# A change to a kernel

A Trainium2 kernel in Tile for eight cores. Each change is traced through the code before it is run; then its result is given, and at the end why.

## The inputs

From the reference program:

~~~python
D_MODEL = 1024
BATCH = 1
SEQ = 1024
DEPTH = 1
HEAD_DIM = 64
DSA_HEADS = 8
DIFF_HEADS = 4
DIFF_DIM = 64
IDX_HEADS = 8
IDX_DIM = 64
TOPK_MAX = 256
D_FF = 4 * D_MODEL
ROPE_THETA = 10000.0
EPS = 1e-6
Q_BLOCK = 128
NEG = -1e30
DSA_W = DSA_HEADS * HEAD_DIM
DIFF_W = DIFF_HEADS * 2 * DIFF_DIM
MIX_W = DSA_W + DIFF_W
IN_SIZES = (DSA_W, DSA_W, DSA_W,
            IDX_HEADS * IDX_DIM, IDX_DIM, IDX_HEADS,
            DIFF_W, DIFF_W, DIFF_W)
IN_COLS = int(sum(IN_SIZES))
SPLIT_POINTS = tuple(int(v) for v in np.cumsum(IN_SIZES)[:-1])
kernel_name = "hybrid_dsa_diffattn_sandwich_block"
f32 = jnp.float32
_drawn_inputs = setup_float32
def setup_float32(seed: int = 0) -> dict:
    key = jax.random.key(0)
    ks = jax.random.split(key, 16)
    nrm = jax.random.normal
    x = nrm(ks[0], (BATCH, SEQ, D_MODEL), f32)
    w_in = nrm(ks[1], (DEPTH, D_MODEL, IN_COLS), f32) * D_MODEL ** -0.5
    w_out = nrm(ks[2], (DEPTH, MIX_W, D_MODEL), f32) * MIX_W ** -0.5
    w_up = nrm(ks[3], (DEPTH, D_MODEL, D_FF), f32) * D_MODEL ** -0.5
    w_down = nrm(ks[4], (DEPTH, D_FF, D_MODEL), f32) * D_FF ** -0.5
    g_pre_mix = 1.0 + 0.02 * nrm(ks[5], (DEPTH, D_MODEL), f32)
    g_post_mix = 1.0 + 0.02 * nrm(ks[6], (DEPTH, D_MODEL), f32)
    g_pre_mlp = 1.0 + 0.02 * nrm(ks[7], (DEPTH, D_MODEL), f32)
    g_post_mlp = 1.0 + 0.02 * nrm(ks[8], (DEPTH, D_MODEL), f32)
    g_diff_sub = 1.0 + 0.02 * nrm(ks[9], (DEPTH, 2 * DIFF_DIM), f32)
    lambda_q1 = 0.1 * nrm(ks[10], (DEPTH, DIFF_DIM), f32)
    lambda_k1 = 0.1 * nrm(ks[11], (DEPTH, DIFF_DIM), f32)
    lambda_q2 = 0.1 * nrm(ks[12], (DEPTH, DIFF_DIM), f32)
    lambda_k2 = 0.1 * nrm(ks[13], (DEPTH, DIFF_DIM), f32)
    return {"x": x, "w_in": w_in, "w_out": w_out, "w_up": w_up, "w_down": w_down,
            "g_pre_mix": g_pre_mix, "g_post_mix": g_post_mix,
            "g_pre_mlp": g_pre_mlp, "g_post_mlp": g_post_mlp,
            "g_diff_sub": g_diff_sub,
            "lambda_q1": lambda_q1, "lambda_k1": lambda_k1,
            "lambda_q2": lambda_q2, "lambda_k2": lambda_k2}
def setup_float32(seed=0):
    import zlib
    import numpy as np
    out = dict(_drawn_inputs(seed))
    spreads = {}
    factors = {'g_post_mix': 3.651,
     'g_pre_mlp': 13.243,
     'g_post_mlp': 19.133,
     'g_diff_sub': 3.414,
     'lambda_q1': 8.0,
     'lambda_q2': 2.841}
    for name, (base, spread) in spreads.items():
        noise = np.random.default_rng([zlib.crc32(name.encode()), seed]).standard_normal(out[name].shape)
        drawn = base * np.exp(spread * noise) if base else spread * noise
        out[name] = __import__('jax').numpy.asarray(drawn.astype(out[name].dtype))
    for name, factor in factors.items():
        out[name] = (out[name] * factor).astype(out[name].dtype)
    return out
def setup_inputs():
    return {k: jnp.asarray(v).astype(jnp.bfloat16) for k, v in setup_float32(0).items()}
~~~

## The kernel

This version passes the check below. Parts that the changes do not touch are left out, as marked.

~~~python
import math
import ml_dtypes
import numpy as np
import concourse.bass as bass
import concourse.tile as tile
from concourse import mybir
BF = mybir.dt.bfloat16
F32 = mybir.dt.float32
F16 = mybir.dt.float16
ALU = mybir.AluOpType
ACTF = mybir.ActivationFunctionType
AX = mybir.AxisListType
S = 1024
D = 1024
OQA, OKA, OVA, OQI, OKI, OWI, OQD, OKD, OVD = 0, 512, 1024, 1536, 2048, 2112, 2120, 2632, 3144
TOPK = 256
NROUND = 13
SAFE = (60.0 * 8.0) ** 2
EPS = 1e-6
BIGM = 1e30
BIGC = 30000.0
GROUPS = [list(range(8))]
def input_shard_spec():
    return {}
def _consts():
    bf = ml_dtypes.bfloat16
    inv = 1.0 / (10000.0 ** (np.arange(0, 64, 2, dtype=np.float32) / 64))
    ang = np.arange(S, dtype=np.float32)[:, None] * inv[None, :]
    cos, sin = np.cos(ang), np.sin(ang)
    cs = np.stack([np.tile(cos, (1, 4)), np.tile(sin, (1, 4))], 1)
    csn = np.concatenate([cos, cos, -sin, sin], 1)
    rot = np.zeros((128, 128), np.float32)
    for b in range(2):
        for d in range(32):
            rot[64 * b + d, 64 * b + d + 32] = -1.0
            rot[64 * b + d + 32, 64 * b + d] = 1.0
    pos = np.arange(128)[None, :] * 8 + np.arange(8)[:, None]
    caus = np.where(np.arange(S)[None, None, :] <= pos[:, :, None], 0.0, -BIGC)
    cs_k = cs.reshape(8, 128, 2, 128).transpose(1, 0, 2, 3)
    cs_o = csn.reshape(128, 8, 128).transpose(1, 0, 2)
    idn = np.stack([np.eye(128), rot.T], 1)
    c = {"csk": cs_k, "cso": cs_o, "caus": caus, "idn": idn}
    return {k: np.ascontiguousarray(v).astype(bf) for k, v in c.items()}
def kernel(tc: tile.TileContext, ins: dict, outs: list) -> None:
    nc = tc.nc
    out = outs[0]
    C = {k: nc.inline_tensor(v, name=k + "_const") for k, v in _consts().items()}
    pid = nc.partition_id()
    x = ins["x"][0]
    w_in = ins["w_in"][0].rearrange("(k p) c -> p k c", p=128)
    w_out = ins["w_out"][0].rearrange("(k p) c -> p k c", p=128)
    w_up = ins["w_up"][0].rearrange("(k p) c -> p k c", p=128)
    w_down = ins["w_down"][0].rearrange("(k p) c -> p k c", p=128)
    ld = nc.sync.dma_start
    lda = nc.scalar.dma_start
    ldp = nc.gpsimd.dma_start
    V, A, P, G = nc.vector, nc.scalar, nc.tensor, nc.gpsimd
    from contextlib import ExitStack
    es = ExitStack()
    with es:
        cst = es.enter_context(tc.sbuf_pool(name="cst", bufs=1))
        big = es.enter_context(tc.sbuf_pool(name="big", bufs=1))
        ps = es.enter_context(tc.psum_pool(name="ps", bufs=1))
        KB = 1024
        def T(name, shape, dt, kb):
            return big.tile(shape, dt, name=name, offset=int(kb * KB))
        def psA(name, dt=F32, n=1024):
            return ps.tile([128, n], dt, name=name, tag="A", bufs=2)
        def after(inst, prev):
            tc.add_manual_dep(inst.ins, prev.ins.name, mybir.DependencyInfo(mybir.DependencyClass.NoSync, mybir.DependencyReason.DATA), reason="order")
        def psB(name, dt=F32, n=512):
            return ps.tile([128, n], dt, name=name, tag="B", bufs=4)
        idn = cst.tile([128, 2, 128], BF, name="idn")
        ld(out=idn[:], in_=C["idn"][:])
        ident, rotT = idn[:, 0, :], idn[:, 1, :]
        g2 = cst.tile([17, 128], BF, name="g2")
        lda(out=g2[0:8, :], in_=ins["g_pre_mix"][0].rearrange("(k p) -> k p", p=128))
        lda(out=g2[8:16, :], in_=ins["g_pre_mlp"][0].rearrange("(k p) -> k p", p=128))
        lda(out=g2[16:17, :], in_=ins["g_diff_sub"][0:1, :])
        xs = [T(f"x{t}", [128, D], BF, 2 * t) for t in range(8)]
        for t in range(8):
            ld(out=xs[t][:], in_=x[128 * t : 128 * t + 128, :])
        wkv = T("wkv", [128, 8, 256], BF, 42)
        for j, off in enumerate((OKA, OKD)):
            ld(out=wkv[:, :, 64 * j : 64 * j + 64], in_=w_in[:, :, bass.ds(pid * 64 + off, 64)])
        csk = T("csk", [128, 8, 2, 128], BF, 64)
        ld(out=csk[:], in_=C["csk"][:])
        widx = T("widx", [128, 8, 584], BF, 32)
        ld(out=widx[:], in_=w_in[:, :, OQI : OQI + 584])
        xo = cst.tile([128, D], BF, name="xo")
        ld(out=xo[:], in_=x.rearrange("(i r) d -> i r d", r=8)[:, bass.ds(pid, 1), :])
        cson = cst.tile([128, 128], BF, name="cson")
        ld(out=cson[:], in_=C["cso"][bass.ds(pid, 1), :, :])
        for j, off in enumerate((OVA, OVD)):
            ld(out=wkv[:, :, 128 + 64 * j : 192 + 64 * j], in_=w_in[:, :, bass.ds(pid * 64 + off, 64)])
        caus = cst.tile([128, S], BF, name="caus")
        ld(out=caus[:], in_=C["caus"][bass.ds(pid, 1), :, :])
        wqs = []
        for a, off in enumerate((OQA, OQD)):
            w = T(f"wq{a}", [128, 8, 512], BF, 112 + 8 * a)
            ld(out=w[:], in_=w_in[:, :, off : off + 512])
            wqs.append(w)
        ones = cst.tile([128, 128], BF, name="ones")
        V.memset(ones[:], 1.0)
        mhalf = cst.tile([128, 8], F32, name="mhalf")
        V.memset(mhalf[:], -0.5)
        def rsqrt(dst, ms):
            G.tensor_tensor(out=dst, in0=ms, in1=mhalf[:, 0 : ms.shape[-1]], op=ALU.pow)
        def rsqrt_eps(dst, ms):
            V.tensor_scalar(out=ms, in0=ms, scalar1=EPS, scalar2=None, op0=ALU.add)
            rsqrt(dst, ms)
        jks = []
        def mean_sq(dst, src, n, w=None):
            w = w or src.shape[-1]
            jk = T(f"junk{len(jks)}", [128, w], BF, 82)
            jks.append(jk)
            return A.activation(out=jk[:], in_=src, func=ACTF.Square, scale=float(n) ** -0.5, accum_out=dst)
        pe_order = ExitStack()
        pe_order.enter_context(tc.manual_schedule(engines={mybir.EngineType.PE}))
        def warm(n):
            pw_ = psB("warm")
            for _ in range(n):
                P.matmul(pw_[:], lhsT=ones[:], rhs=xo[:, 0:512], start=True, stop=True)
        pw0 = psB("warm0")
        for _ in range(44):
            P.matmul(pw0[:, 0:128], lhsT=ones[:], rhs=ones[:], start=True, stop=True)
        pg = psB("pg", BF)
        P.transpose(out=pg[:, 0:17], in_=g2[:], identity=ident[0:17, 0:17])
        gT = cst.tile([128, 17], F32, name="gT")
        V.tensor_copy(out=gT[:], in_=pg[:, 0:17])
        ssk = cst.tile([128, 8], F32, name="ssk")
        rk = cst.tile([128, 8], F32, name="rk")
        hT = T("hT", [128, 8, S], BF, 16)
        csr = T("csr", [128, 2, S], BF, 84)
        def xt(hf, ks):
            for k in ks:
                pt = psA("pt", BF, 512) if k % 4 == 3 else psB("pt", BF)
                for j in range(4):
                    P.transpose(out=pt[:, 128 * j : 128 * j + 128], in_=xs[4 * hf + j][:, 128 * k : 128 * k + 128], identity=ident)
                dst = hT[:, k, 512 * hf : 512 * hf + 512]
                V.tensor_scalar(out=dst, in0=pt[:], scalar1=gT[:, k : k + 1], scalar2=None, op0=ALU.mult)
        for hf in range(2):
            for j in range(4):
                mean_sq(ssk[:, 4 * hf + j : 4 * hf + j + 1], xs[4 * hf + j][:], D)
            rsqrt_eps(rk[:, 4 * hf : 4 * hf + 4], ssk[:, 4 * hf : 4 * hf + 4])
        csr_act = [None, None]
        def csr_half(hf):
            dr = T(f"dr{hf}", [128, 4, 128], BF, 92 + hf)
            for j in range(4):
                V.tensor_scalar(out=dr[:, j, :], in0=ident, scalar1=rk[:, 4 * hf + j : 4 * hf + j + 1], scalar2=None, op0=ALU.mult)
            pc = psA("pc")
            for a in range(2):
                for j in range(4):
                    P.matmul(pc[:, 512 * a + 128 * j : 512 * a + 128 * j + 128], lhsT=csk[:, 4 * hf + j, a, :], rhs=dr[:, j, :], start=True, stop=True)
            csr_act[hf] = A.activation(out=csr[:, :, 512 * hf : 512 * hf + 512], in_=pc[:].rearrange("p (a s) -> p a s", a=2), func=ACTF.Copy)
        rix = [0]
        def rope_t(dst, raw_ps, hf):
            i = rix[0] % 3
            rix[0] += 1
            raw = T(f"raw{rix[0]}", [128, 512], BF, 70.5 + 3 * i)
            t1 = T(f"rt1{rix[0]}", [128, 512], BF, 71.5 + 3 * i)
            t2 = T(f"rt2{rix[0]}", [128, 512], BF, 72.5 + 3 * i)
            sl = slice(512 * hf, 512 * hf + 512)
            A.activation(out=raw[:], in_=raw_ps, func=ACTF.Copy)
            def finish():
                rp = psB("rot")
                P.matmul(rp[:], lhsT=rotT, rhs=raw[:], start=True, stop=True)
                V.tensor_tensor(out=t1[:], in0=raw[:], in1=csr[:, 0, sl], op=ALU.mult)
                V.tensor_tensor(out=t2[:], in0=rp[:], in1=csr[:, 1, sl], op=ALU.mult)
                V.tensor_tensor(out=dst, in0=t1[:], in1=t2[:], op=ALU.add)
            return finish
        def gather(dst, src):
            with tc.collective(replica_groups=GROUPS, shared_outs=[dst[:]], sems=1) as cc:
                (recv,) = cc.sems
                inc = cc.remote_dma_broadcast_einops(dst[:], src[:], remote_sem=recv, repeat="R p f -> S p R f")
                cc.wait_inc(recv, inc, acquire=[dst[:]])
        VW = 1042
# ... lines 178 to 180 left out
        vm = T("vm", [128, VW], BF, 68)
        kiT = T("kiT", [128, S], BF, 80)
        wkd = T("wkd", [128, 8, 2, 64], BF, 46)
        def kproj(hf):
            pk = psB("pk")[:]
            for k in range(8):
                P.matmul(pk, lhsT=wkv[:, k, 0:128], rhs=hT[:, k, 512 * hf : 512 * hf + 512], start=(k == 0), stop=(k == 7))
            return rope_t(km[:, 512 * hf : 512 * hf + 512], pk, hf)
        def kiproj(hf):
            pk = psB("pki")[:]
            for k in range(8):
                P.matmul(pk, lhsT=wkd[:, k, :, :].rearrange("p a c -> p (a c)"), rhs=hT[:, k, 512 * hf : 512 * hf + 512], start=(k == 0), stop=(k == 7))
            return rope_t(kiT[:, 512 * hf : 512 * hf + 512], pk, hf)
        vmv = vm[:, 0:1040].rearrange("p (t a d) -> p t a d", t=8, a=2)
        G.memset(vm[:], 1.0)
        def vproj(t):
            for k in range(8):
                P.matmul(pvs[t][:, 128 * (t % 4) : 128 * (t % 4) + 128], lhsT=hT[:, k, 128 * t : 128 * t + 128], rhs=wkv[:, k, 128:256], start=(k == 0), stop=(k == 7))
        def vstore(t):
            A.activation(out=vmv[:, t, :, 0:64], in_=pvs[t][:, 128 * (t % 4) : 128 * (t % 4) + 128].rearrange("p (a d) -> p a d", a=2), func=ACTF.Copy, scale=rk[:, t : t + 1])
        xt(0, range(8))
        xt(1, range(5))
        fk0 = kproj(0)
        xt(1, range(5, 8))
        csr_half(0)
        fk1 = kproj(1)
        fk0()
        hTo = cst.tile([128, 8, 128], BF, name="hTo")
        for kk in range(2):
            pt = psB("pto", BF)
            for j in range(4):
                c = 512 * kk + 128 * j
                P.transpose(out=pt[:, 128 * j : 128 * j + 128], in_=xo[:, c : c + 128], identity=ident)
            V.tensor_tensor(
                out=hTo[:, 4 * kk : 4 * kk + 4, :],
                in0=pt[:].rearrange("p (j s) -> p j s", j=4),
                in1=gT[:, 4 * kk : 4 * kk + 4].unsqueeze(2).to_broadcast([128, 4, 128]),
                op=ALU.mult,
            )
        csr_half(1)
        fk1()
        gather(kvK, km)
        ksq = T("ksq", [128, S], BF, 53)
        A.activation(out=ksq[:], in_=km[:], func=ACTF.Square)
        sso = cst.tile([128, 1], F32, name="sso")
        after(mean_sq(sso[:], xo[:], D), csr_act[0])
        rso = cst.tile([128, 1], F32, name="rso")
        rsqrt_eps(rso[:], sso[:])
        dro = cst.tile([128, 128], BF, name="dro")
        G.tensor_scalar(out=dro[:], in0=ident, scalar1=rso[:], scalar2=None, op0=ALU.mult)
        def rope_n(dst, raw_ps, nm, kb, E=V):
            raw = T("rn" + nm, [128, 8, 64], BF, kb)
            t1 = T("rn1" + nm, [128, 8, 64], BF, kb + 1)
            t2 = T("rn2" + nm, [128, 8, 64], BF, kb + 2)
            A.activation(out=raw[:].rearrange("p h d -> p (h d)"), in_=raw_ps, func=ACTF.Copy, scale=rso[:])
            E.tensor_tensor(out=t1[:], in0=raw[:], in1=cson[:, 0:64].unsqueeze(1).to_broadcast([128, 8, 64]), op=ALU.mult)
            for b in range(2):
                E.tensor_tensor(
                    out=t2[:, :, 32 * b : 32 * b + 32],
                    in0=raw[:, :, 32 - 32 * b : 64 - 32 * b],
                    in1=cson[:, 64 + 32 * b : 96 + 32 * b].unsqueeze(1).to_broadcast([128, 8, 32]),
                    op=ALU.mult,
                )
            return E.tensor_tensor(out=dst, in0=t1[:], in1=t2[:], op=ALU.add)
        pq = psB("pqi")
        for k in range(8):
            P.matmul(pq[:], lhsT=hTo[:, k, :], rhs=widx[:, k, 0:512], start=(k == 0), stop=(k == 7))
        qin = T("qin", [128, 8, 64], BF, 55)
        rope_n(qin[:], pq[:], "i", 56)
        pw = psB("pw")
        for k in range(8):
            P.matmul(pw[:, 0:8], lhsT=hTo[:, k, :], rhs=widx[:, k, 576:584], start=(k == 0), stop=(k == 7))
        wix = cst.tile([128, 8], F32, name="wix")
        V.tensor_copy(out=wix[:], in_=pw[:, 0:8])
        dgw = cst.tile([128, 8, 128], BF, name="dgw")
        for h in range(8):
            if h < 4:
                A.activation(out=dgw[:, h, :], in_=ident, func=ACTF.Copy, scale=wix[:, h : h + 1])
            else:
                G.tensor_scalar(out=dgw[:, h, :], in0=ident, scalar1=wix[:, h : h + 1], scalar2=None, op0=ALU.mult)
        wkd_copy = G.tensor_copy(out=wkd[:], in_=widx[:, :, 512:576].unsqueeze(2).to_broadcast([128, 8, 2, 64]))
        fi0 = kiproj(0)
        pn = psA("pn")
        for n in range(2):
            P.matmul(pn[:, 512 * n : 512 * n + 512], lhsT=ones[:], rhs=ksq[:, 512 * n : 512 * n + 512], start=True, stop=True)
        V.tensor_reduce(out=vm[:, 1040:1041], in_=pn[:], axis=AX.X, op=ALU.max)
        fi1 = kiproj(1)
        fi0()
        qiT = cst.tile([128, 4, 128], BF, name="qiT")
        pt = psB("ptqi", BF)
        for m in range(4):
            P.transpose(out=pt[:, 128 * m : 128 * m + 128], in_=qin[:, 2 * m : 2 * m + 2, :].rearrange("p h d -> p (h d)"), identity=ident)
        V.tensor_copy(out=qiT[:].rearrange("p a b -> p (a b)"), in_=pt[:])
        qn = T("qn", [128, 8, 2, 64], BF, 76.5)
        def qproj(a):
            pq2 = psB("pq2")
            for k in range(8):
                P.matmul(pq2[:], lhsT=hTo[:, k, :], rhs=wqs[a][:, k, :], start=(k == 0), stop=(k == 7))
                if k == 3 and a == 0:
                    fi1()
            return rope_n(qn[:, :, a, :], pq2[:], f"q{a}", 73.5 - 3 * a, V if a == 0 else G)
        qproj(0)
        pvs = {}
        pvs[0] = pvs[1] = psA("pv")
        psc = psA("psc")
        def logits(m):
            pls = [[psB("pl") for _ in range(2)] for _ in range(2)]
            rl = [[T(f"rl{m}_{n}_{b}", [128, 512], BF, 88 + 4 * (m % 2) + 2 * n + b) for b in range(2)] for n in range(2)]
            for n in range(2):
                for b in range(2):
                    P.matmul(pls[n][b][:], lhsT=qiT[64 * b : 64 * b + 64, m, :], rhs=kiT[64 * b : 64 * b + 64, 512 * n : 512 * n + 512], start=True, stop=True)
            for n in range(2):
                A.activation(out=rl[n][0][:], in_=pls[n][0][:], func=ACTF.Relu)
                V.tensor_scalar(out=rl[n][1][:], in0=pls[n][1][:], scalar1=0.0, scalar2=None, op0=ALU.max)
            return rl
        def weigh(m, rl):
            for n in range(2):
                for b in range(2):
                    P.matmul(psc[:, 512 * n : 512 * n + 512], lhsT=dgw[:, 2 * m + b, :], rhs=rl[n][b][:], start=(m == 0 and b == 0), stop=(m == 3 and b == 1))
        rls = [logits(0)]
        vproj(0)
        vproj(1)
        for m in range(4):
            if m < 3:
                rls.append(logits(m + 1))
            weigh(m, rls[m])
        for t in range(2):
            vstore(t)
        q1_done = qproj(1)
        for tt in range(2, 8, 2):
            pvs[tt] = pvs[tt + 1] = psB("pvb")
            for t in (tt, tt + 1):
                vproj(t)
            for t in (tt, tt + 1):
                vstore(t)
        gather(kvV, vm)
        qT = cst.tile([128, 8, 128], BF, name="qT")
        pt = psB("ptq", BF, 1024)
        for r in range(8):
            P.transpose(out=pt[:, 128 * r : 128 * r + 128], in_=qn[:, r, :, :].rearrange("p a d -> p (a d)"), identity=ident)
        A.activation(out=qT[:].rearrange("p a b -> p (a b)"), in_=pt[:], func=ACTF.Copy)
        amax = cst.tile([128, 1], F32, name="amax")
        V.tensor_reduce(out=amax[:], in_=psc[:], axis=AX.X, op=ALU.max, apply_absolute_value=True)
        bnd = cst.tile([128, 1], F32, name="bnd")
        V.tensor_scalar(out=bnd[:], in0=amax[:], scalar1=1.001, scalar2=1e-20, op0=ALU.mult, op1=ALU.add)
        ibnd = cst.tile([128, 1], F32, name="ibnd")
        V.reciprocal(out=ibnd[:], in_=bnd[:])
        sc = T("sc", [128, S], F16, 0)
        sc_inst = V.scalar_tensor_tensor(out=sc[:], in0=psc[:], scalar=ibnd[:], in1=caus[:], op0=ALU.mult, op1=ALU.add)
        dumpd = T("dumpd", [128, S], BF, 4)
        step = [2.003 / 2.0 ** (i + 1) for i in range(NROUND)]
        th = cst.tile([128, 1], F32, name="th", bufs=3)
        V.memset(th[:], -1.0 + step[0])
        def sm(name):
            return cst.tile([128, 1], F32, name=name, bufs=3)
        t_round = []
        for i in range(NROUND):
            last = i == NROUND - 1
            cd, qs, tn = sm("cd"), sm("qs"), sm("th")
            V.tensor_scalar(out=dumpd[:], in0=sc[:], scalar1=th[:], scalar2=None, op0=ALU.is_ge, op1=ALU.add, accum_out=cd[:])
            V.tensor_scalar(out=qs[:], in0=cd[:], scalar1=TOPK - 0.5, scalar2=step[i], op0=ALU.is_ge, op1=ALU.mult)
            t_round.append(V.tensor_scalar(out=tn[:], in0=th[:], scalar1=qs[:], scalar2=step[i] if last else step[i + 1], op0=ALU.add, op1=ALU.subtract))
            th = tn
        lo, hi = th, sm("hi")
        V.tensor_scalar(out=hi[:], in0=lo[:], scalar1=step[-1], scalar2=None, op0=ALU.add)
        def late(inst):
            after(inst, wkd_copy)
        lmb = cst.tile([128, 4, 64], BF, name="lmb")
        for j, n in enumerate(("lambda_q1", "lambda_k1", "lambda_q2", "lambda_k2")):
            late(ldp(out=lmb[:, j, :], in_=ins[n][0:1, :].to_broadcast([128, 64])))
        gpm = cst.tile([128, D], BF, name="gpm")
        late(ldp(out=gpm[:], in_=ins["g_post_mix"][0:1, :].to_broadcast([128, D])))
        gpl = cst.tile([128, D], BF, name="gpl")
        late(ldp(out=gpl[:], in_=ins["g_post_mlp"][0:1, :].to_broadcast([128, D])))
        lpr = cst.tile([128, 2, 64], F32, name="lpr")
        G.tensor_tensor(out=lpr[:], in0=lmb[:, 0:4:2, :], in1=lmb[:, 1:4:2, :], op=ALU.mult)
        def later(inst):
            after(inst, sc_inst)
            return inst
        rob = cst.tile([128, 1], BF, name="rob")
        later(V.tensor_copy(out=rob[:], in_=rso[:]))
        rinv = cst.tile([128, 1], F32, name="rinv")
        V.reciprocal(out=rinv[:], in_=rob[:])
        lsm = cst.tile([128, 2], F32, name="lsm")
        later(V.tensor_reduce(out=lsm[:], in_=lpr[:], axis=AX.X, op=ALU.add))
        lex = cst.tile([128, 2], F32, name="lex")
        A.activation(out=lex[:], in_=lsm[:], func=ACTF.Exp)
        lam = cst.tile([128, 1], F32, name="lam")
        lam_init = 0.8 - 0.6 * math.exp(0.0)
        V.scalar_tensor_tensor(out=lam[:], in0=lex[:, 0:1], scalar=lam_init, in1=lex[:, 1:2], op0=ALU.add, op1=ALU.subtract)
        gs8 = cst.tile([128, 1], F32, name="gs8")
        G.tensor_scalar(out=gs8[:], in0=gT[:, 16:17], scalar1=1.0 - lam_init, scalar2=None, op0=ALU.mult)
        qsq = T("qsq", [128, 16, 64], BF, 82)
        qn3 = qn[:].rearrange("p r a d -> p (r a) d")
        G.tensor_tensor(out=qsq[:], in0=qn3, in1=qn3, op=ALU.mult)
        qss = T("qss", [128, 16, 32], F32, 94)
        G.tensor_tensor(out=qss[:], in0=qsq[:, :, 0:32], in1=qsq[:, :, 32:64], op=ALU.add)
        w = 16
        while w:
            qss_done = G.tensor_tensor(out=qss[:, :, 0:w], in0=qss[:, :, 0:w], in1=qss[:, :, w : 2 * w], op=ALU.add)
            w //= 2
        mix = cst.tile([128, D], BF, name="mix")
        PTs = T("PT", [128, 2, 8, 2, 4, 128], BF, 96)
        PT = [PTs[:, g] for g in range(2)]
        for g in range(2):
            for kb in range(1, 8):
                after(G.memset(PT[g][:, kb, :, :, 0 : 16 * kb], 0.0), q1_done if g == 0 else qss_done)
        def combine(g, os):
            ri = cst.tile([128, 2, 2], F32, name="ri", bufs=2)
            ri2 = cst.tile([128, 2], F32, name="ri2", bufs=2)
            dt2 = cst.tile([128, 2, 2, 64], F32, name="dt2", bufs=2)
            od = cst.tile([128, 2, 2, 64], F32, name="od", bufs=2)
            for h, o in enumerate(os):
                V.reciprocal(out=ri[:, h, :], in_=o[:, :, 0, 64])
                V.tensor_tensor(out=ri2[:, h : h + 1], in0=ri[:, h, 1:2], in1=lam[:], op=ALU.mult)
                A.activation(out=dt2[:, h, :, :], in_=o[:, 1, :, 0:64], func=ACTF.Copy, scale=ri2[:, h : h + 1])
                V.scalar_tensor_tensor(out=od[:, h, :, :], in0=o[:, 0, :, 0:64], scalar=ri[:, h, 0:1], in1=dt2[:, h, :, :], op0=ALU.mult, op1=ALU.subtract)
            ss = cst.tile([128, 2], F32, name="dss", bufs=2)
            djk = cst.tile([128, 128], BF, name="djk")
            for h in range(2):
                A.activation(out=djk[:], in_=od[:, h, :, :].rearrange("p a d -> p (a d)"), func=ACTF.Square, scale=128.0**-0.5, accum_out=ss[:, h : h + 1])
            rs = cst.tile([128, 2], F32, name="drs", bufs=2)
            rsqrt_eps(rs[:], ss[:])
            for h in range(2):
                c = 512 + 256 * g + 128 * h
                V.tensor_scalar(out=mix[:, c : c + 128], in0=od[:, h, :, :].rearrange("p a d -> p (a d)"), scalar1=rs[:, h : h + 1], scalar2=None, op0=ALU.mult)
        def pv_diff(g):
            accs = [psB("accd") for _ in range(2)]
            for j in range(4):
                h0 = 2 * ((4 * g + j) // 2)
# ... lines 411 to 421 left out
            combs[g] = [a[:, 0:260].rearrange("p (c a d) -> p c a d", c=2, a=2) for a in accs]
        combs = [None, None]
        def scores(g, kb):
            q0 = 16 * kb
            n = 128 - q0
            st = psA("st")
            sv = st[:].rearrange("p (a z) -> p a z", a=2)[:, :, 0 : 4 * n].rearrange("p a (j n) -> p a j n", j=4)
            for j in range(4):
                r = 4 * g + j
                for a in range(2):
                    P.matmul(sv[:, a, j, :], lhsT=kvK[64 * a : 64 * a + 64, r, 128 * kb : 128 * kb + 128], rhs=qT[64 * a : 64 * a + 64, r, q0:128], start=(a == 0 or j == 0), stop=(a == 0))
            P.matmul(sv[:, 1, :, 0:16], lhsT=caus[:, 128 * kb : 128 * kb + 128], rhs=ident[:, q0 : q0 + 16].unsqueeze(1).to_broadcast([128, 4, 16]), start=False, stop=True)
            A.activation(out=PT[g][:, kb, :, :, q0:128], in_=sv, func=ACTF.Exp, scale=0.125)
        for kb in range(8):
            scores(0, kb)
            warm(2 if kb < 4 else 1)
        qmx = cst.tile([128, 1], BF, name="qmx")
        after(V.tensor_reduce(out=qmx[:], in_=qss[:, :, 0], axis=AX.X, op=ALU.max), t_round[9])
        pqm = psB("pqm", BF)
        P.transpose(out=pqm[0:1, 0:128], in_=qmx[:], identity=ident)
        qn2 = cst.tile([1, 1], F32, name="qn2")
        V.tensor_reduce(out=qn2[:], in_=pqm[0:1, 0:128], axis=AX.X, op=ALU.max)
        pvd = pv_diff(0)
        for kb in range(8):
            scores(1, kb)
            next(pvd)
        next(pvd, None)
        cs = sm("cs")
        gt = T("gt", [128, S], BF, 10)
        V.tensor_scalar(out=gt[:], in0=sc[:], scalar1=hi[:], scalar2=None, op0=ALU.is_ge, op1=ALU.add, accum_out=cs[:])
        ge = T("ge", [128, S], BF, 8)
        V.tensor_scalar(out=ge[:], in0=sc[:], scalar1=lo[:], scalar2=None, op0=ALU.is_ge)
        room = sm("room")
        V.tensor_scalar(out=room[:], in0=cs[:], scalar1=-1.0, scalar2=TOPK + 0.5, op0=ALU.mult, op1=ALU.add)
        cum = T("cum", [128, S], F16, 12)
        se = T("se", [128, S], BF, 2)
        sel = T("sel", [128, S], BF, 6)
        selT = T("selT", [128, 8, 128], BF, 92)
        for n in range(2):
            sl = slice(512 * n, 512 * n + 512)
            V.tensor_tensor_scan(out=cum[:, sl], data0=ge[:, sl], data1=gt[:, sl], initial=0.0 if n == 0 else cum[:, 511:512], op0=ALU.add, op1=ALU.subtract)
            V.scalar_tensor_tensor(out=se[:, sl], in0=cum[:, sl], scalar=room[:], in1=ge[:, sl], op0=ALU.is_le, op1=ALU.mult)
            V.tensor_tensor(out=sel[:, sl], in0=se[:, sl], in1=gt[:, sl], op=ALU.max)
            ptm = psB("ptm", BF)
            for j in range(4):
                c = 512 * n + 128 * j
                P.transpose(out=ptm[:, 128 * j : 128 * j + 128], in_=sel[:, c : c + 128], identity=ident)
            V.tensor_copy(out=selT[:, 4 * n : 4 * n + 4, :], in_=ptm[:].rearrange("p (j s) -> p j s", j=4))
        def masks(g):
            for kb in range(8):
                q0 = 16 * kb
                pa = PT[g][:, kb, 0, :, q0:128]
                V.tensor_tensor(out=pa, in0=pa, in1=selT[:, kb, q0:128].unsqueeze(1).to_broadcast([128, 4, 128 - q0]), op=ALU.mult)
        def dsa_norm(g, av):
            ra = cst.tile([128, 4], F32, name="ra", bufs=2)
            V.reciprocal(out=ra[:], in_=av[:, :, 64])
            V.tensor_tensor(out=mix[:, 256 * g : 256 * g + 256].rearrange("p (j d) -> p j d", j=4), in0=av[:, :, 0:64], in1=ra[:].unsqueeze(2).to_broadcast([128, 4, 64]), op=ALU.mult)
        def pv_dsa(g):
            acc = psB("acca")
            for kb in range(8):
                for j in range(4):
                    r = 4 * g + j
                    P.matmul(acc[:, 65 * j : 65 * j + 65], lhsT=PT[g][:, kb, 0, j, :], rhs=kvV[:, r, 130 * kb : 130 * kb + 65], start=(kb == 0 and j == 0), stop=(kb == 7 and j == 3))
            return acc[:, 0:260].rearrange("p (j d) -> p j d", j=4)
        combine(0, combs[0])
        for _ in pv_diff(1):
# ... lines 488 to 492 left out
        kn2 = cst.tile([1, 1], F32, name="kn2")
        V.tensor_reduce(out=kn2[:], in_=kvV[0:1, :, 1040], axis=AX.X, op=ALU.max)
        flag = cst.tile([1, 1], mybir.dt.int32, name="flag")
        V.tensor_scalar(out=flag[:], in0=qn2[:], scalar1=kn2[:], scalar2=SAFE, op0=ALU.mult, op1=ALU.is_le)
# ... lines 497 to 500 left out
        with tc.If(fv < 1):
# ... lines 502 to 513 left out
            with tc.For_i(0, 2, 1) as a:
                with tc.For_i(0, 8, 1) as r:
# ... lines 516 to 518 left out
                    mx = cst.tile([128, 1], F32, name="mx")
# ... lines 520 to 565 left out
        mixT = cst.tile([128, 8, 128], BF, name="mixT")
# ... lines 567 to 577 left out
        yss = cst.tile([128, 2], F32, name="yss")
# ... lines 579 to 585 left out
        yms = cst.tile([128, 1], F32, name="yms")
        V.tensor_scalar(out=yms[:], in0=yss[:, 0:1], scalar1=yss[:, 1:2], scalar2=EPS, op0=ALU.add, op1=ALU.add)
        yrs = cst.tile([128, 1], F32, name="yrs")
# ... lines 589 to 594 left out
        a1T = cst.tile([128, 8, 128], BF, name="a1T")
# ... lines 596 to 620 left out
        after(V.scalar_tensor_tensor(out=x1[:], in0=y[:], scalar=yrs[:], in1=gpm[:], op0=ALU.mult, op1=ALU.mult), a1_lastv)
        V.tensor_tensor(out=x1[:], in0=x1[:], in1=xo[:], op=ALU.add)
        ss1 = cst.tile([128, 1], F32, name="ss1")
        jk1 = T("jk1", [128, D], BF, 140)
        jk1_act = A.activation(out=jk1[:], in_=x1[:], func=ACTF.Square, scale=float(D) ** -0.5, accum_out=ss1[:])
        r1 = cst.tile([128, 1], F32, name="r1")
        rsqrt_eps(r1[:], ss1[:])
        rho = cst.tile([128, 1], F32, name="rho")
        V.tensor_tensor(out=rho[:], in0=r1[:], in1=rinv[:], op=ALU.mult)
        irho = cst.tile([128, 1], F32, name="irho")
        V.reciprocal(out=irho[:], in_=rho[:])
        irho2 = cst.tile([128, 1], F32, name="irho2")
        V.tensor_tensor(out=irho2[:], in0=irho[:], in1=irho[:], op=ALU.mult)
        zeps = cst.tile([128, 1], F32, name="zeps")
        V.scalar_tensor_tensor(out=zeps[:], in0=irho2[:], scalar=EPS, in1=irho2[:], op0=ALU.mult, op1=ALU.mult)
        y2 = psA("y2")
        zss = cst.tile([128, 2], F32, name="zss")
# ... lines 638 to 644 left out
        zms = cst.tile([128, 1], F32, name="zms")
        V.tensor_scalar(out=zms[:], in0=zss[:, 0:1], scalar1=zss[:, 1:2], scalar2=zeps[:], op0=ALU.add, op1=ALU.add)
        zrs = cst.tile([128, 1], F32, name="zrs")
# ... lines 648 to 658 left out
~~~

## The check

Each version is built for the chip and then run in the instruction-level simulator with its race detector on. The run must end, and the outputs must be finite and agree with the reference within bounds. A version can fail by a data race, a semaphore race, a deadlock, NaN or inf, wrong values, a read of memory that it has not written, or a refusal by the build. The simulator fills memory that was never written with NaN and refuses most reads of bytes that still belong to an earlier tile. Tile gives a tile its slot at its first write; tiles of one tag take their slots in the order in which the code first writes them, while other ready work may be reordered; a deadlock over slots is found when the kernel is built.

## Change 1, to the kernel above

~~~diff
--- before.py
+++ after.py
@@ -68,8 +68,12 @@
             return ps.tile([128, n], dt, name=name, tag="A", bufs=2)
         def after(inst, prev):
             tc.add_manual_dep(inst.ins, prev.ins.name, mybir.DependencyInfo(mybir.DependencyClass.NoSync, mybir.DependencyReason.DATA), reason="order")
-        def psB(name, dt=F32, n=512):
-            return ps.tile([128, n], dt, name=name, tag="B", bufs=4)
+        ring = [[0, 1, 2, 3], 0]
+        def psB(name, dt=F32, n=512, slot=None):
+            if slot is None:
+                slot = ring[0][ring[1] % len(ring[0])]
+                ring[1] += 1
+            return ps.tile([128, n], dt, name=name, tag=f"B{slot}", bufs=1)
         idn = cst.tile([128, 2, 128], BF, name="idn")
         ld(out=idn[:], in_=C["idn"][:])
         ident, rotT = idn[:, 0, :], idn[:, 1, :]
@@ -83,18 +87,20 @@
         wkv = T("wkv", [128, 8, 256], BF, 42)
         for j, off in enumerate((OKA, OKD)):
             ld(out=wkv[:, :, 64 * j : 64 * j + 64], in_=w_in[:, :, bass.ds(pid * 64 + off, 64)])
+        xo = cst.tile([128, D], BF, name="xo")
+        ld(out=xo[:], in_=x.rearrange("(i r) d -> i r d", r=8)[:, bass.ds(pid, 1), :])
         csk = T("csk", [128, 8, 2, 128], BF, 64)
         ld(out=csk[:], in_=C["csk"][:])
         widx = T("widx", [128, 8, 584], BF, 32)
         ld(out=widx[:], in_=w_in[:, :, OQI : OQI + 584])
-        xo = cst.tile([128, D], BF, name="xo")
-        ld(out=xo[:], in_=x.rearrange("(i r) d -> i r d", r=8)[:, bass.ds(pid, 1), :])
         cson = cst.tile([128, 128], BF, name="cson")
         ld(out=cson[:], in_=C["cso"][bass.ds(pid, 1), :, :])
         for j, off in enumerate((OVA, OVD)):
             ld(out=wkv[:, :, 128 + 64 * j : 192 + 64 * j], in_=w_in[:, :, bass.ds(pid * 64 + off, 64)])
         caus = cst.tile([128, S], BF, name="caus")
         ld(out=caus[:], in_=C["caus"][bass.ds(pid, 1), :, :])
+        cauz = cst.tile([128, S], BF, name="cauz")
+        V.tensor_scalar(out=cauz[:], in0=caus[:], scalar1=0.5 * BIGC, scalar2=2 * BIGM / BIGC, op0=ALU.add, op1=ALU.mult)
         wqs = []
         for a, off in enumerate((OQA, OQD)):
             w = T(f"wq{a}", [128, 8, 512], BF, 112 + 8 * a)
@@ -102,6 +108,9 @@
             wqs.append(w)
         ones = cst.tile([128, 128], BF, name="ones")
         V.memset(ones[:], 1.0)
+        hlv = cst.tile([128, NROUND], F32, name="hlv")
+        for i in range(NROUND):
+            V.memset(hlv[:, i : i + 1], 2.003 / 2.0 ** (i + 1))
         mhalf = cst.tile([128, 8], F32, name="mhalf")
         V.memset(mhalf[:], -0.5)
         def rsqrt(dst, ms):
@@ -117,8 +126,8 @@
             return A.activation(out=jk[:], in_=src, func=ACTF.Square, scale=float(n) ** -0.5, accum_out=dst)
         pe_order = ExitStack()
         pe_order.enter_context(tc.manual_schedule(engines={mybir.EngineType.PE}))
-        def warm(n):
-            pw_ = psB("warm")
+        def warm(n, slot=None):
+            pw_ = psB("warm", slot=slot)
             for _ in range(n):
                 P.matmul(pw_[:], lhsT=ones[:], rhs=xo[:, 0:512], start=True, stop=True)
         pw0 = psB("warm0")
@@ -141,7 +150,7 @@
                 V.tensor_scalar(out=dst, in0=pt[:], scalar1=gT[:, k : k + 1], scalar2=None, op0=ALU.mult)
         for hf in range(2):
             for j in range(4):
-                mean_sq(ssk[:, 4 * hf + j : 4 * hf + j + 1], xs[4 * hf + j][:], D)
+                sq_last = mean_sq(ssk[:, 4 * hf + j : 4 * hf + j + 1], xs[4 * hf + j][:], D)
             rsqrt_eps(rk[:, 4 * hf : 4 * hf + 4], ssk[:, 4 * hf : 4 * hf + 4])
         csr_act = [None, None]
         def csr_half(hf):
@@ -154,6 +163,7 @@
                     P.matmul(pc[:, 512 * a + 128 * j : 512 * a + 128 * j + 128], lhsT=csk[:, 4 * hf + j, a, :], rhs=dr[:, j, :], start=True, stop=True)
             csr_act[hf] = A.activation(out=csr[:, :, 512 * hf : 512 * hf + 512], in_=pc[:].rearrange("p (a s) -> p a s", a=2), func=ACTF.Copy)
         rix = [0]
+        raws = []
         def rope_t(dst, raw_ps, hf):
             i = rix[0] % 3
             rix[0] += 1
@@ -161,7 +171,9 @@
             t1 = T(f"rt1{rix[0]}", [128, 512], BF, 71.5 + 3 * i)
             t2 = T(f"rt2{rix[0]}", [128, 512], BF, 72.5 + 3 * i)
             sl = slice(512 * hf, 512 * hf + 512)
-            A.activation(out=raw[:], in_=raw_ps, func=ACTF.Copy)
+            raw_act = A.activation(out=raw[:], in_=raw_ps, func=ACTF.Copy)
+            after(raw_act, sq_last)
+            raws.append(raw_act)
             def finish():
                 rp = psB("rot")
                 P.matmul(rp[:], lhsT=rotT, rhs=raw[:], start=True, stop=True)
@@ -186,10 +198,13 @@
             for k in range(8):
                 P.matmul(pk, lhsT=wkv[:, k, 0:128], rhs=hT[:, k, 512 * hf : 512 * hf + 512], start=(k == 0), stop=(k == 7))
             return rope_t(km[:, 512 * hf : 512 * hf + 512], pk, hf)
-        def kiproj(hf):
+        def kiproj(hf, mid=()):
             pk = psB("pki")[:]
             for k in range(8):
                 P.matmul(pk, lhsT=wkd[:, k, :, :].rearrange("p a c -> p (a c)"), rhs=hT[:, k, 512 * hf : 512 * hf + 512], start=(k == 0), stop=(k == 7))
+                if k == 3:
+                    for f in mid:
+                        f()
             return rope_t(kiT[:, 512 * hf : 512 * hf + 512], pk, hf)
         vmv = vm[:, 0:1040].rearrange("p (t a d) -> p t a d", t=8, a=2)
         G.memset(vm[:], 1.0)
@@ -203,8 +218,6 @@
         fk0 = kproj(0)
         xt(1, range(5, 8))
         csr_half(0)
-        fk1 = kproj(1)
-        fk0()
         hTo = cst.tile([128, 8, 128], BF, name="hTo")
         for kk in range(2):
             pt = psB("pto", BF)
@@ -217,8 +230,17 @@
                 in1=gT[:, 4 * kk : 4 * kk + 4].unsqueeze(2).to_broadcast([128, 4, 128]),
                 op=ALU.mult,
             )
+        fk1 = kproj(1)
+        fk0()
         csr_half(1)
-        fk1()
+        pq = psB("pqi")
+        for k in range(8):
+            P.matmul(pq[:], lhsT=hTo[:, k, :], rhs=widx[:, k, 0:512], start=(k == 0), stop=(k == 7))
+            if k == 3:
+                fk1()
+        pw = psB("pw")
+        for k in range(8):
+            P.matmul(pw[:, 0:8], lhsT=hTo[:, k, :], rhs=widx[:, k, 576:584], start=(k == 0), stop=(k == 7))
         gather(kvK, km)
         ksq = T("ksq", [128, S], BF, 53)
         A.activation(out=ksq[:], in_=km[:], func=ACTF.Square)
@@ -242,35 +264,29 @@
                     op=ALU.mult,
                 )
             return E.tensor_tensor(out=dst, in0=t1[:], in1=t2[:], op=ALU.add)
-        pq = psB("pqi")
-        for k in range(8):
-            P.matmul(pq[:], lhsT=hTo[:, k, :], rhs=widx[:, k, 0:512], start=(k == 0), stop=(k == 7))
         qin = T("qin", [128, 8, 64], BF, 55)
         rope_n(qin[:], pq[:], "i", 56)
-        pw = psB("pw")
-        for k in range(8):
-            P.matmul(pw[:, 0:8], lhsT=hTo[:, k, :], rhs=widx[:, k, 576:584], start=(k == 0), stop=(k == 7))
         wix = cst.tile([128, 8], F32, name="wix")
         V.tensor_copy(out=wix[:], in_=pw[:, 0:8])
-        dgw = cst.tile([128, 8, 128], BF, name="dgw")
-        for h in range(8):
-            if h < 4:
-                A.activation(out=dgw[:, h, :], in_=ident, func=ACTF.Copy, scale=wix[:, h : h + 1])
-            else:
-                G.tensor_scalar(out=dgw[:, h, :], in0=ident, scalar1=wix[:, h : h + 1], scalar2=None, op0=ALU.mult)
         wkd_copy = G.tensor_copy(out=wkd[:], in_=widx[:, :, 512:576].unsqueeze(2).to_broadcast([128, 8, 2, 64]))
         fi0 = kiproj(0)
         pn = psA("pn")
         for n in range(2):
             P.matmul(pn[:, 512 * n : 512 * n + 512], lhsT=ones[:], rhs=ksq[:, 512 * n : 512 * n + 512], start=True, stop=True)
         V.tensor_reduce(out=vm[:, 1040:1041], in_=pn[:], axis=AX.X, op=ALU.max)
-        fi1 = kiproj(1)
-        fi0()
         qiT = cst.tile([128, 4, 128], BF, name="qiT")
-        pt = psB("ptqi", BF)
-        for m in range(4):
-            P.transpose(out=pt[:, 128 * m : 128 * m + 128], in_=qin[:, 2 * m : 2 * m + 2, :].rearrange("p h d -> p (h d)"), identity=ident)
-        V.tensor_copy(out=qiT[:].rearrange("p a b -> p (a b)"), in_=pt[:])
+        def qi_t():
+            pt = psB("ptqi", BF)
+            for m in range(4):
+                P.transpose(out=pt[:, 128 * m : 128 * m + 128], in_=qin[:, 2 * m : 2 * m + 2, :].rearrange("p h d -> p (h d)"), identity=ident)
+            V.tensor_copy(out=qiT[:].rearrange("p a b -> p (a b)"), in_=pt[:])
+        fi1 = kiproj(1, (qi_t, fi0))
+        dgw = cst.tile([128, 8, 128], BF, name="dgw")
+        for h in range(8):
+            if h < 4:
+                after(A.activation(out=dgw[:, h, :], in_=ident, func=ACTF.Copy, scale=wix[:, h : h + 1]), raws[2])
+            else:
+                G.tensor_scalar(out=dgw[:, h, :], in0=ident, scalar1=wix[:, h : h + 1], scalar2=None, op0=ALU.mult)
         qn = T("qn", [128, 8, 2, 64], BF, 76.5)
         def qproj(a):
             pq2 = psB("pq2")
@@ -281,29 +297,39 @@
             return rope_n(qn[:, :, a, :], pq2[:], f"q{a}", 73.5 - 3 * a, V if a == 0 else G)
         qproj(0)
         pvs = {}
-        pvs[0] = pvs[1] = psA("pv")
-        psc = psA("psc")
-        def logits(m):
-            pls = [[psB("pl") for _ in range(2)] for _ in range(2)]
-            rl = [[T(f"rl{m}_{n}_{b}", [128, 512], BF, 88 + 4 * (m % 2) + 2 * n + b) for b in range(2)] for n in range(2)]
-            for n in range(2):
-                for b in range(2):
-                    P.matmul(pls[n][b][:], lhsT=qiT[64 * b : 64 * b + 64, m, :], rhs=kiT[64 * b : 64 * b + 64, 512 * n : 512 * n + 512], start=True, stop=True)
-            for n in range(2):
-                A.activation(out=rl[n][0][:], in_=pls[n][0][:], func=ACTF.Relu)
-                V.tensor_scalar(out=rl[n][1][:], in0=pls[n][1][:], scalar1=0.0, scalar2=None, op0=ALU.max)
+        ring[0] = [0, 1]
+        pscs = [psB("psc", slot=2 + n) for n in range(2)]
+        units = [(m, n) for n in range(2) for m in range(4)]
+        def logits(i):
+            m, n = units[i]
+            pl = psA("pl")
+            rl = [T(f"rl{m}_{n}_{b}", [128, 512], BF, 88 + 2 * (i % 3) + b) for b in range(2)]
+            for b in range(2):
+                P.matmul(pl[:, 512 * b : 512 * b + 512], lhsT=qiT[64 * b : 64 * b + 64, m, :], rhs=kiT[64 * b : 64 * b + 64, 512 * n : 512 * n + 512], start=True, stop=True)
+            A.activation(out=rl[0][:], in_=pl[:, 0:512], func=ACTF.Relu)
+            V.tensor_scalar(out=rl[1][:], in0=pl[:, 512:1024], scalar1=0.0, scalar2=None, op0=ALU.max)
             return rl
-        def weigh(m, rl):
-            for n in range(2):
-                for b in range(2):
-                    P.matmul(psc[:, 512 * n : 512 * n + 512], lhsT=dgw[:, 2 * m + b, :], rhs=rl[n][b][:], start=(m == 0 and b == 0), stop=(m == 3 and b == 1))
-        rls = [logits(0)]
-        vproj(0)
-        vproj(1)
-        for m in range(4):
-            if m < 3:
-                rls.append(logits(m + 1))
-            weigh(m, rls[m])
+        def weigh(i, rl):
+            m, n = units[i]
+            for b in range(2):
+                P.matmul(pscs[n][:], lhsT=dgw[:, 2 * m + b, :], rhs=rl[b][:], start=(m == 0 and b == 0), stop=(m == 3 and b == 1))
+        sc = T("sc", [128, S], F32, 0)
+        amx = cst.tile([128, 2], F32, name="amx")
+        def scored(n):
+            V.tensor_reduce(out=amx[:, n : n + 1], in_=pscs[n][:], axis=AX.X, op=ALU.max, apply_absolute_value=True)
+            return V.tensor_tensor(out=sc[:, 512 * n : 512 * n + 512], in0=pscs[n][:], in1=cauz[:, 512 * n : 512 * n + 512], op=ALU.min)
+        rls = [logits(0), logits(1)]
+        for i in range(8):
+            weigh(i, rls[i])
+            if i < 6:
+                rls.append(logits(i + 2))
+            if i == 3:
+                scored(0)
+            if i == 0:
+                pvs[0] = pvs[1] = psB("pvb")
+                vproj(0)
+                vproj(1)
+        ring[0] = [0, 1, 2, 3]
         for t in range(2):
             vstore(t)
         q1_done = qproj(1)
@@ -320,29 +346,24 @@
             P.transpose(out=pt[:, 128 * r : 128 * r + 128], in_=qn[:, r, :, :].rearrange("p a d -> p (a d)"), identity=ident)
         A.activation(out=qT[:].rearrange("p a b -> p (a b)"), in_=pt[:], func=ACTF.Copy)
         amax = cst.tile([128, 1], F32, name="amax")
-        V.tensor_reduce(out=amax[:], in_=psc[:], axis=AX.X, op=ALU.max, apply_absolute_value=True)
-        bnd = cst.tile([128, 1], F32, name="bnd")
-        V.tensor_scalar(out=bnd[:], in0=amax[:], scalar1=1.001, scalar2=1e-20, op0=ALU.mult, op1=ALU.add)
-        ibnd = cst.tile([128, 1], F32, name="ibnd")
-        V.reciprocal(out=ibnd[:], in_=bnd[:])
-        sc = T("sc", [128, S], F16, 0)
-        sc_inst = V.scalar_tensor_tensor(out=sc[:], in0=psc[:], scalar=ibnd[:], in1=caus[:], op0=ALU.mult, op1=ALU.add)
+        V.tensor_scalar(out=amax[:], in0=amx[:, 0:1], scalar1=amx[:, 1:2], scalar2=1e-20, op0=ALU.max, op1=ALU.max)
+        stp = cst.tile([128, NROUND], F32, name="stp")
+        V.tensor_scalar(out=stp[:], in0=hlv[:], scalar1=amax[:], scalar2=None, op0=ALU.mult)
+        th = cst.tile([128, 1], F32, name="th", bufs=3)
+        V.tensor_scalar(out=th[:], in0=amax[:], scalar1=-1.001, scalar2=stp[:, 0:1], op0=ALU.mult, op1=ALU.add)
+        sc_inst = scored(1)
         dumpd = T("dumpd", [128, S], BF, 4)
-        step = [2.003 / 2.0 ** (i + 1) for i in range(NROUND)]
-        th = cst.tile([128, 1], F32, name="th", bufs=3)
-        V.memset(th[:], -1.0 + step[0])
         def sm(name):
             return cst.tile([128, 1], F32, name=name, bufs=3)
         t_round = []
         for i in range(NROUND):
-            last = i == NROUND - 1
             cd, qs, tn = sm("cd"), sm("qs"), sm("th")
             V.tensor_scalar(out=dumpd[:], in0=sc[:], scalar1=th[:], scalar2=None, op0=ALU.is_ge, op1=ALU.add, accum_out=cd[:])
-            V.tensor_scalar(out=qs[:], in0=cd[:], scalar1=TOPK - 0.5, scalar2=step[i], op0=ALU.is_ge, op1=ALU.mult)
-            t_round.append(V.tensor_scalar(out=tn[:], in0=th[:], scalar1=qs[:], scalar2=step[i] if last else step[i + 1], op0=ALU.add, op1=ALU.subtract))
+            V.tensor_scalar(out=qs[:], in0=cd[:], scalar1=TOPK - 0.5, scalar2=stp[:, i : i + 1], op0=ALU.is_ge, op1=ALU.mult)
+            t_round.append(V.tensor_scalar(out=tn[:], in0=th[:], scalar1=qs[:], scalar2=stp[:, min(i + 1, NROUND - 1) : min(i + 1, NROUND - 1) + 1], op0=ALU.add, op1=ALU.subtract))
             th = tn
         lo, hi = th, sm("hi")
-        V.tensor_scalar(out=hi[:], in0=lo[:], scalar1=step[-1], scalar2=None, op0=ALU.add)
+        V.tensor_scalar(out=hi[:], in0=lo[:], scalar1=stp[:, NROUND - 1 : NROUND], scalar2=None, op0=ALU.add)
         def late(inst):
             after(inst, wkd_copy)
         lmb = cst.tile([128, 4, 64], BF, name="lmb")
~~~

### Trace

1. The diff, hunk by hunk.
 - `psB`: tag "B" with four buffers becomes tags B0 to B3 with one buffer each, chosen by `ring` or by `slot`.
 - Loads: `xo` moves ahead of `csk`. New `cauz` [128,1024] BF, written by VectorE from `caus`.
 - New `hlv` [128,13] F32, memset column by column.
 - `warm` gains `slot`. `sq_last`, `raws` and an `after` edge are added in `rope_t`.
 - `kiproj` gains `mid`. `hTo`, `kproj(1)`, `pqi` and `pw` are reordered, and `fk1` runs inside the `pqi` loop.
 - `dgw` moves after `kiproj(1)`; `qi_t` and `fi0` move inside it.
 - Logits become eight units in tag A. `pscs` holds two single-bank tiles in B2 and B3. `sc` becomes F32. New `amx` [128,2].
 - The search takes its steps from `stp`, with `amax` formed from `amx`.

2. PSUM space. Tag A is two buffers of 1024 F32, 4 KiB or two banks each: four banks. B0 to B3 are one bank each. That makes 8 banks, all that the Trainium skill's PSUM page gives per partition. `psB("ptq", BF, 1024)` is 2 KiB, one bank. The space fits.

3. Ring values in the opening. `warm0` takes 0 and `pg` 1. `xt(0, range(8))` makes six `psB` calls, numbers 2 to 7, because k=3 and k=7 use `psA`. `xt(1, range(5))` makes four, 8 to 11. `pk` of `kproj(0)` is 12, slot 0. Two more are 13 and 14. `pto` is 15 and 16, slots 3 and 0. Does `pto` at slot 0 wait for ever on `pk`? Its reader is `raw_act`, which waits on `sq_last`, and that needs only an x load. It drains.

4. Ring values in the middle: `pk` of `kproj(1)` 17 (slot 1), rot of `fk0` 18 (2), `pqi` 19 (3), rot of `fk1` 20 (0), `pw` 21 (1), `pki` 22 (2), `pki` 23 (3), `ptqi` 24 (0), rot of `fi0` 25 (1), `pq2` 26 (2), rot of `fi1` 27 (3). The second `pki` needs `pqi` drained by the Copy in `rope_n`, which needs `rso`, which comes from `xo`, and none of that waits on the second `pki`. `ptqi` needs `qin`, which also comes from `pqi`. The rot of `fi0` needs `pw` read by `V.tensor_copy(out=wix[:], in_=pw[:, 0:8])`. No cycle appears. Each rot and the open accumulation occupy different banks, so the start flag of one cannot clear the other's bits.

5. The `raw` buffers. `kproj(0)`, `kproj(1)` and the two `kiproj` calls use i = 0, 1, 2, 0. The fourth reuses 70.5 KiB after `fk0` has been traced. `qn` at 76.5 overlaps the third, whose `fi0` is traced inside `kiproj(1)`, before `qproj(0)`. `raws[2]` exists when `dgw` is built, since four entries have been appended by then.

6. The logits loop. `ring[0] = [0, 1]`, and `ring[1]` is 28. `pscs[0]` follows `pq2` in B2 and `pscs[1]` follows the rot in B3. `pvb` takes 28 % 2 = 0, B0, after `ptqi`. The `rl` tiles are 1 KiB at 88 + 2*(i % 3) + b, so unit 3 reuses unit 0's bytes. Unit 3's `logits` is traced at i=1, after `weigh(0)`. At i=7 only `weigh(7)` runs. For n=0 the start is at m=0, b=0 and the stop at m=3, b=1, that is unit 3; n=1 covers units 4 to 7 in the other bank. The sums are whole.

7. Who calls `scored`? In the loop the only call is `if i == 3: scored(0)`. It reduces `pscs[0]` into `amx[:, 0:1]` and writes `sc[:, 0:512]`. At i=7 nothing calls `scored(1)`. The other call is `sc_inst = scored(1)`, after `stp` and `th` are made.

8. The first reader of the second column is `V.tensor_scalar(out=amax[:], in0=amx[:, 0:1], scalar1=amx[:, 1:2], scalar2=1e-20, op0=ALU.max, op1=ALU.max)`. It stands before `sc_inst = scored(1)`. Is there another writer of `amx[:, 1:2]`? `amx` is declared once by `cst.tile([128, 2], F32, name="amx")`, gets no memset, and its only writer is the `tensor_reduce` in `scored(n)`. With n=0 that covers 4 of the 8 bytes per partition.

9. Could reordering put the reduce of `scored(1)` first? Dependencies follow the order in which the code traces accesses. The read of column 1 is traced first, so the later write is a write after read and must wait for it. On every schedule `amax` reads four bytes per partition that nobody wrote under this name. Column 0 has already given the tile its slot, so the read reaches memory filled with NaN. From there `amax` would feed `stp` and the first `th`, so the threshold search would start from it.

10. The remaining PSUM places. After `ring[0] = [0, 1, 2, 3]` the count is 29: `pq2` of `qproj(1)` takes B1, `pvb` for tt=2 takes B2, tt=4 takes B3, tt=6 takes B0, and `ptq` takes B1. B3 belongs to `pscs[1]` until `scored(1)`, which is traced later, after `gather(kvV, vm)`. Does that close a cycle? `scored(1)` needs `weigh(7)`, `cauz` and the read of `amx`; none of these needs the `pvb` tiles or `vm`, and only PE is held to code order. By data alone it can run early. Whether `tc.collective` holds back later VectorE work is not shown, so a deadlock there is at most possible.

11. `sc` in F32 covers 0 to 4 KiB, and `se` starts at 2 KiB. The last printed reads of `sc` are those making `gt` and `ge`, before `se` is first written; `gt` at 10, `ge` at 8 and `dumpd` at 4 lie outside. `cauz` is about +1e30 on allowed positions and -1e30 on others, and is written before `scored(0)`. The scalar operands of `th` and `tn` that are tiles are [P, 1] F32, legal on VectorE. `_consts` is fully printed; `pv_diff` is partly left out and nothing here rests on it.

12. Weighing. The read of `amx[:, 1:2]` ahead of its only writer is certain on every schedule, and the simulator meets it at `amax`. The B3 wait of step 10 is only possible and ranks below. The forecast is a read of never-written memory.

Verdict before the run: it reads memory that it has not written, or goes out of bounds (chance of passing: 3 in 100).

### Result

The version read memory that it had not written, or went out of bounds.

~~~text
concourse.bass_interp.WorkerFailure: Worker process crashed during simulation: 1 (exit code 1), 3 (exit code 1)
Worker 1 raised RuntimeError: Attempt to read data for sbuf tensor amx_550 (id: 79) accessed memory that's uninitialized
(The other workers' errors are in this exception's `raised`, and on stderr.)
~~~

## Trying a fix

Steps 8 and 9 found it: worker 1's `amx_550` is `amx`, and its uninitialized bytes are column 1, read by `amax` before `scored(1)`. The reduce must be traced first; calling it at i=7 also frees B3 before the `pvb` tiles of step 10.

~~~diff
--- before.py
+++ after.py
@@ -324,6 +324,6 @@
             if i < 6:
                 rls.append(logits(i + 2))
-            if i == 3:
-                scored(0)
+            if i % 4 == 3:
+                sc_inst = scored(i // 4)
             if i == 0:
                 pvs[0] = pvs[1] = psB("pvb")
@@ -352,5 +352,4 @@
         th = cst.tile([128, 1], F32, name="th", bufs=3)
         V.tensor_scalar(out=th[:], in0=amax[:], scalar1=-1.001, scalar2=stp[:, 0:1], op0=ALU.mult, op1=ALU.add)
-        sc_inst = scored(1)
         dumpd = T("dumpd", [128, S], BF, 4)
         def sm(name):
~~~

Units 3 and 7 end the two sums, so both columns of `amx` and both halves of `sc` are written before `amax` and the search. No tile or byte is added, and `sc_inst` keeps the second half's instruction for `later`. B3 is read before its next tile is traced. What remains is a fault the crash hid, in F32 `sc` at a left-out use or in the new selection values; neither is visible in the printed lines. Chance of passing: 87 in 100.

The patched version passed the check.

The run confirms the moved call; the patched version was not run on a chip. It cures the fault: each `amx` column is written before it is read. Given up is the change's late place for the second half's `scored`: its write of `sc` now precedes `stp` and `th` in code order. Whether B3's later order would have deadlocked this run did not test. The risk of a left-out use of `sc` rested on lines that are not printed.

## Why change 1 failed

The order in which the code issues accesses decides: a read issued before its only writer holds that writer back, so no schedule can fill the bytes first.

The kernel before the change reduced the whole of `psc` into `amax` in one instruction, so no half could be missing.

On a chip (not run) `amax` would take the largest of column 0, whatever those bytes held and 1e-20, and `stp` and the first `th` would be scaled by it. By the code the search range would then ignore the second half's peak.

The trace in hindsight. The forecast was right, by the true cause. Step 8 decided it, after step 7 found both calls of `scored`; step 9 rightly ruled out reordering. Recounted, the ring numbers 12 to 33, the slots and the eight banks agree with the code. Step 3 is wrong that `sq_last` "needs only an x load": it also writes its `junk` tile at 82, bytes shared with the seven earlier ones, so it needs those released too; the conclusion stands. The doubt of step 10 is settled for the slots: a deadlock over them is found when the kernel is built, and the failing version got past the build into simulation. The patched version reads B3 before its next tile, so its pass says nothing more of the late order.

To carry over. When a whole-tensor reduction is split into per-half calls of a helper, check that every column has its writer issued before the first line that combines them, above all where one call is placed late for scheduling.
